# A change to a kernel

A Trainium2 kernel in Tile for eight cores. Each change is traced through the code before it is run; then its result is given, and at the end why.

## The inputs

From the reference program:

~~~python
D_MODEL = 1024
BATCH = 1
SEQ = 256
DEPTH = 1
D_MIX = 2 * D_MODEL
D_SSD = D_MIX // 2
D_SC = D_MIX - D_SSD
SSD_HEADDIM = 64
SSD_HEADS = D_SSD // SSD_HEADDIM
SSD_GROUPS = 4
SSD_HPG = SSD_HEADS // SSD_GROUPS
SSD_STATE = 128
SSD_CONV = 4
D_XBC = D_SSD + 2 * SSD_GROUPS * SSD_STATE
CHUNK = 128
SC_GROUPS = 16
SC_CONV = 3
N_META = 16
META_PAD = CHUNK - N_META
IN_COLS = D_SSD + D_XBC + SSD_HEADS + 3 * D_SC
N_EXPERT_GROUPS = 4
EXPERTS_PER_GROUP = 4
N_EXPERTS = N_EXPERT_GROUPS * EXPERTS_PER_GROUP
TOP_K = 2
D_EXPERT = 512
EPS = 1e-6
kernel_name = "hymba_ssd_shortconv_hier_moe_block"
_drawn_inputs = setup_float32
def setup_float32(seed: int = 0) -> dict:
    key = jax.random.key(0)
    ks = jax.random.split(key, 24)
    f32 = jnp.float32
    nrm = lambda k, shp, s: (jax.random.normal(k, shp, f32) * s)
    dt0 = jnp.exp(jax.random.uniform(ks[6], (DEPTH, SSD_HEADS), f32, np.log(1e-3), np.log(1e-1)))
    return {
        "x": jax.random.normal(ks[0], (BATCH, SEQ, D_MODEL), f32),
        "meta_tokens": nrm(ks[1], (N_META, D_MODEL), 1.0),
        "norm_mix": 1.0 + nrm(ks[2], (DEPTH, D_MODEL), 0.02),
        "w_in": nrm(ks[3], (DEPTH, D_MODEL, IN_COLS), D_MODEL ** -0.5),
        "ssd_conv_w": nrm(ks[4], (DEPTH, SSD_CONV, D_XBC), SSD_CONV ** -0.5),
        "ssd_conv_b": nrm(ks[5], (DEPTH, D_XBC), 0.02),
        "dt_bias": dt0 + jnp.log(-jnp.expm1(-dt0)),
        "A_log": jnp.log(jax.random.uniform(ks[7], (DEPTH, SSD_HEADS), f32, 1.0, 16.0)),
        "D_skip": 1.0 + nrm(ks[8], (DEPTH, SSD_HEADS), 0.1),
        "ssd_norm": 1.0 + nrm(ks[9], (DEPTH, D_SSD), 0.02),
        "sc_conv_w": nrm(ks[10], (DEPTH, SC_CONV, D_SC), SC_CONV ** -0.5),
        "sc_norm": 1.0 + nrm(ks[11], (DEPTH, D_SC), 0.02),
        "w_out": nrm(ks[12], (DEPTH, D_MIX, D_MODEL), D_MIX ** -0.5),
        "norm_ffn": 1.0 + nrm(ks[13], (DEPTH, D_MODEL), 0.02),
        "router_group_w": nrm(ks[14], (DEPTH, D_MODEL, N_EXPERT_GROUPS), D_MODEL ** -0.5),
        "router_group_b": nrm(ks[15], (DEPTH, N_EXPERT_GROUPS), 0.01),
        "router_expert_w": nrm(ks[16], (DEPTH, D_MODEL, N_EXPERTS), D_MODEL ** -0.5),
        "router_expert_b": nrm(ks[17], (DEPTH, N_EXPERTS), 0.01),
        "expert_w_gate": nrm(ks[18], (DEPTH, N_EXPERTS, D_MODEL, D_EXPERT), D_MODEL ** -0.5),
        "expert_w_up": nrm(ks[19], (DEPTH, N_EXPERTS, D_MODEL, D_EXPERT), D_MODEL ** -0.5),
        "expert_w_down": nrm(ks[20], (DEPTH, N_EXPERTS, D_EXPERT, D_MODEL), D_EXPERT ** -0.5),
        "norm_final": 1.0 + nrm(ks[21], (D_MODEL,), 0.02),
    }
def setup_float32(seed=0):
    import zlib
    import numpy as np
    out = dict(_drawn_inputs(seed))
    spreads = {}
    factors = {'ssd_conv_b': 2.734,
     'ssd_norm': 2.791,
     'sc_norm': 4.348,
     'norm_ffn': 3.066,
     'router_group_b': 64.0,
     'router_expert_b': 6.744,
     'norm_final': 7.586}
    for name, (base, spread) in spreads.items():
        noise = np.random.default_rng([zlib.crc32(name.encode()), seed]).standard_normal(out[name].shape)
        drawn = base * np.exp(spread * noise) if base else spread * noise
        out[name] = __import__('jax').numpy.asarray(drawn.astype(out[name].dtype))
    for name, factor in factors.items():
        out[name] = (out[name] * factor).astype(out[name].dtype)
    return out
def setup_inputs():
    return {k: jnp.asarray(v).astype(jnp.bfloat16) for k, v in setup_float32(0).items()}
~~~

## The kernel

This version passes the check below. Parts that the changes do not touch are left out, as marked.

~~~python
import numpy as np
import ml_dtypes
import concourse.bass as bass
from concourse import mybir
F32 = mybir.dt.float32
BF = mybir.dt.bfloat16
I32 = mybir.dt.int32
AF = mybir.ActivationFunctionType
# ... lines 9 to 15 stand in the diff
def _consts():
    p = np.arange(128)
    ident = np.eye(128, dtype=np.float32)
    triu = (p[:, None] <= p[None, :]).astype(np.float32)
    iota1 = np.broadcast_to(np.arange(1, 65, dtype=np.float32), (128, 64))
    kmask = np.zeros((128, 3, 2), np.float32)
    kmask[:16, 0] = 0.125
    kmask[:, 1:] = 0.125
    f32 = np.concatenate([ident, triu, iota1, kmask.reshape(128, 6)], 1)
    striu = (p[:, None] < p[None, :]).astype(np.float32)
    ones = np.ones((128, 128), np.float32)
    lim = np.where(p[:, None] <= p[None, :], 0.0, -30000.0)
    sel = np.zeros((128, 2, 32), np.float32)
    for b in range(2):
        sel[p, b, b * 16 + p % 16] = 1.0
    iz = np.zeros((128, 64), np.float32)
    iz[np.arange(32), np.arange(32)] = 1.0
    b16 = np.concatenate([ident, striu, ones, lim, sel.reshape(128, 64), iz], 1)
    return f32, b16.astype(ml_dtypes.bfloat16)
def kernel(tc, ins, outs):
    nc = tc.nc
    V, S, G, T, SP = nc.vector, nc.scalar, nc.gpsimd, nc.tensor, nc.sync
    out = outs[0]
# ... lines 39 to 52 stand in the diff
            _n[0] += 1
            return pp.tile(shape, dt, name=f"ps{_n[0]}", tag="ps")
        def st(shape, dt, name):
# ... lines 56 to 118 stand in the diff
        for e in range(2):
            SP.dma_start(out=wg[:, e], in_=ins["expert_w_gate"][0, e].rearrange("(k p) c -> p k c", p=128))
            SP.dma_start(out=wu[:, e], in_=ins["expert_w_up"][0, e].rearrange("(k p) c -> p k c", p=128))
# ... lines 122 to 134 stand in the diff
        r3 = st([128, 2, 1024], BF, "r3")
        r4 = st([128, 2, 1026], BF, "r4")
        with tc.collective(
            replica_groups=[list(range(8))],
            shared_outs=[r0[:], r1[:], U[:], r3[:], r4[:]],
# ... lines 140 to 206 stand in the diff
                T.matmul(
                    rbp[:, 16 + b * 128 : 144 + b * 128], rr[:, 1 + b : 2 + b].to_broadcast([128, 128]), identf,
                    start=True, stop=True,
                )
# ... lines 211 to 258 stand in the diff
                    T.matmul(
# ... lines 260 to 265 stand in the diff
                for kt in (1, 2):
                    V.scalar_tensor_tensor(
# ... lines 268 to 385 stand in the diff
                        T.matmul(
# ... lines 387 to 397 stand in the diff
            V.tensor_scalar(out=st4[:], in0=st4[:], scalar1=1.0 / 256, scalar2=EPS, op0=OP.mult, op1=OP.add)
            G.tensor_tensor(out=st4[:], in0=st4[:], in1=mhalf[0:32, 0:4], op=OP.pow)
            dg = st([32, 4, 32], F32, "dg")
            V.tensor_tensor(
                out=dg[:], in0=identf[0:32, 0:32].unsqueeze(1).to_broadcast([32, 4, 32]),
                in1=st4[:].unsqueeze(2).to_broadcast([32, 4, 32]), op=OP.mult,
# ... lines 404 to 418 stand in the diff
            lgp = ps([32, 21])
            for m in range(8):
                T.matmul(lgp[:, 20:21], hsq[:, m, :], onesf[:, 0:1], start=(m == 0), stop=(m == 7))
            for m in range(8):
                T.matmul(lgp[:, 0:20], hg[:, m, :], wrf[:, m, :], start=(m == 0), stop=(m == 7))
            r2 = st([32, 1], F32, "r2")
            V.tensor_scalar(out=r2[:], in0=lgp[:, 20:21], scalar1=1.0 / 1024, scalar2=EPS, op0=OP.mult, op1=OP.add)
# ... lines 426 to 432 stand in the diff
            pen = st([32, 4], F32, "pen")
            em = st([32, 16], F32, "em")
            t8 = st([32, 8], F32, "t8")
            V.tensor_reduce(out=ngm[:], in_=lg[:, 0:4], axis=AX.X, op=OP.max, negate=True)
            S.activation(gex[:], lg[:, 0:4], AF.Exp, bias=ngm[:], accum_out=gsum[:])
            gmx = st([32, 1], F32, "gmx")
            V.tensor_scalar(out=gmx[:], in0=ngm[:], scalar1=-1.0, scalar2=None, op0=OP.mult)
            V.tensor_scalar(out=pen[:], in0=lg[:, 0:4], scalar1=gmx[:], scalar2=-1e30, op0=OP.is_lt, op1=OP.mult)
            V.tensor_tensor(
                out=em[:].rearrange("p (g e) -> p g e", e=4), in0=lg[:, 4:20].rearrange("p (g e) -> p g e", e=4),
                in1=pen[:].unsqueeze(2).to_broadcast([32, 4, 4]), op=OP.add,
            )
            V.max(out=t8[:], in_=em[:])
            nm1 = st([32, 1], F32, "nm1")
            V.tensor_scalar(out=nm1[:], in0=t8[:, 0:1], scalar1=-1.0, scalar2=None, op0=OP.mult)
            eex = st([32, 16], F32, "eex")
            S.activation(eex[:], em[:], AF.Exp, bias=nm1[:])
            esum = st([32, 1], F32, "esum")
            cmb = st([32, 16], F32, "cmb")
            V.scalar_tensor_tensor(out=cmb[:], in0=em[:], scalar=t8[:, 1:2], in1=eex[:], op0=OP.is_ge, op1=OP.mult, accum_out=esum[:])
# ... lines 453 to 459 stand in the diff
                    T.transpose(hgn[:, m * 128 : m * 128 + 128], hg[:, 4 * i + m, :], identf)
                if i == 0:
# ... lines 462 to 468 stand in the diff
            for i in range(2):
                hnp = ps([32, 512])
                for m in range(4):
                    T.transpose(hnp[:, m * 128 : m * 128 + 128], hT[:, 4 * i + m, :], identf)
                S.activation(hn[:, i * 512 : i * 512 + 512], hnp[:], AF.Copy)
            selw = st([128, 2, 2], F32, "selw")
            V.tensor_copy(selw[:], U[:, :, bass.ds(pid * 2 + 1024, 2)])
            msk = st([128, 2, 2], BF, "msk")
            V.tensor_scalar(out=msk[:], in0=selw[:], scalar1=0.0, scalar2=None, op0=OP.is_gt)
            V.tensor_scalar(out=selw[:], in0=selw[:], scalar1=0.5, scalar2=None, op0=OP.mult)
            pos = ps([128, 4])
            mskf = msk[:].rearrange("p b e -> p (b e)")
            T.matmul(pos[:], striu, mskf, start=True, stop=False, skip_group_check=True)
            T.matmul(pos[:, 2:4], onesb, msk[:, 0, :], start=False, stop=True, skip_group_check=True)
            posm = st([128, 4], F32, "posm")
            V.scalar_tensor_tensor(out=posm[:], in0=pos[:], scalar=1.0, in1=mskf, op0=OP.add, op1=OP.mult)
# ... lines 485 to 499 left out
            for i in range(2):
                xp = ps([128, 4, 128])
                for m in range(4):
                    for b in range(2):
                        T.matmul(
# ... lines 505 to 507 left out
                if i == 0:
                    S.activation(Xg[:, 0:4, :], xp[:], AF.Copy)
                else:
                    V.tensor_copy(Xg[:, 4:8, :], xp[:])
            spp = ps([128, 2, 128], BF)
            for b in range(2):
                T.transpose(spp[:, b, :], Pw[:, b, :], ident)
# ... lines 515 to 517 left out
            for e in range(2):
                gp = ps([128, 4, 64])
                up = ps([128, 4, 64])
                for w, p in ((wg, gp), (wu, up)):
                    for f in range(4):
                        for m in range(8):
                            T.matmul(
# ... lines 525 to 528 left out
                S.activation(gt[:], gp[:], AF.Tanh, scale=0.5)
                V.scalar_tensor_tensor(out=gt[:], in0=gt[:], scalar=1.0, in1=gp[:], op0=OP.add, op1=OP.mult)
                V.tensor_tensor(out=H[:, e], in0=gt[:], in1=up[:], op=OP.mult)
            Y = st([128, 1024], BF, "Y")
            ypp = [ps([128, 512]) for _ in range(2)]
            for c in range(2):
                for f in range(4):
                    for e in range(2):
                        T.matmul(
                            ypp[c][e * 64 : e * 64 + 64, :], H[:, e, f, :], wd[:, e, f, c * 512 : c * 512 + 512],
                            start=(f == 0), stop=(f == 3),
                        )
                if c == 0:
                    S.activation(Y[:, 0:512], ypp[c][:], AF.Copy)
                else:
                    V.tensor_copy(Y[:, 512:1024], ypp[c][:])
            for c in range(2):
                for b in range(2):
                    op_ = ps([128, 512])
                    T.matmul(op_[:], Sc[:, b, :], Y[:, c * 512 : c * 512 + 512], start=True, stop=True)
                    if b == 0:
# ... lines 550 to 556 stand in the diff
            fsq = st([32, 2], F32, "fsq")
            fp = [ps([32, 512]) for _ in range(2)]
            for c in range(2):
                T.matmul(fp[c][:], ident[0:32, 0:32], hn[:, c * 512 : c * 512 + 512], start=True, stop=False)
                for b in range(2):
                    T.matmul(fp[c][:], selb[:, b * 32 : b * 32 + 32], r3[:, b, c * 512 : c * 512 + 512], start=False, stop=(b == 1))
                S.activation(junk[0:32, 0:512], fp[c][:], AF.Square, accum_out=fsq[:, c : c + 1])
                V.tensor_tensor(out=s4o[:, c * 512 : c * 512 + 512], in0=fp[c][:], in1=gfin[:, c * 512 : c * 512 + 512], op=OP.mult)
            fr = st([32, 1], F32, "fr")
            V.tensor_tensor(out=fr[:], in0=fsq[:, 0:1], in1=fsq[:, 1:2], op=OP.add)
            V.tensor_scalar(out=fr[:], in0=fr[:], scalar1=1.0 / 1024, scalar2=EPS, op0=OP.mult, op1=OP.add)
            G.tensor_tensor(out=fr[:], in0=fr[:], in1=mhalf[0:32, 0:1], op=OP.pow)
            V.tensor_copy(s4o[:, 1024:1025], fr[:])
# ... lines 570 to 576 stand in the diff
                V.tensor_scalar(out=fo[:, b, :], in0=r4[:, b, 0:1024], scalar1=fr4[:, b, :], scalar2=None, op0=OP.mult)
                SP.dma_start(out=out[0, b * 128 : b * 128 + 128, :], in_=fo[:, b, :])
~~~

## The check

Each version is built for the chip and then run in the instruction-level simulator with its race detector on. The run must end, and the outputs must be finite and agree with the reference within bounds. A version can fail by a data race, a semaphore race, a deadlock, NaN or inf, wrong values, a read of memory that it has not written, or a refusal by the build. The simulator fills memory that was never written with NaN and refuses most reads of bytes that still belong to an earlier tile. Tile gives a tile its slot at its first write; tiles of one tag take their slots in the order in which the code first writes them, while other ready work may be reordered; a deadlock over slots is found when the kernel is built.

## Change 1, to the kernel above

~~~diff
--- before.py
+++ after.py
@@ -9,7 +9,6 @@
 OP = mybir.AluOpType
 AX = mybir.AxisListType
 EPS = 1e-6
-DBG = False
 def input_shard_spec():
     e = (None, ("core_a", "core_b", "hbm"), None, None)
     return {"expert_w_gate": e, "expert_w_up": e, "expert_w_down": e}
@@ -39,14 +38,11 @@
     cf_np, cb_np = _consts()
     cf_dram = nc.inline_tensor(cf_np, name="cf32")
     cb_dram = nc.inline_tensor(cb_np, name="cb16")
-    def dump(name, ap):
-        if DBG:
-            d = nc.dram_tensor("dbg_" + name, list(ap.shape), ap.dtype)
-            SP.dma_start(out=d[tuple(slice(None) for _ in ap.shape)], in_=ap)
     with (
         tc.sbuf_pool(name="sb", bufs=1) as sb,
         tc.psum_pool(name="pp", bufs=8) as pp,
         nc.allow_non_contiguous_dma(reason="per-core parameter slices"),
+        tc.manual_schedule(),
     ):
         _n = [0]
         def ps(shape, dt=F32):
@@ -56,63 +52,75 @@
             return sb.tile(shape, dt, name=name)
         pid = nc.partition_id([mybir.EngineType.SP, mybir.EngineType.Pool, mybir.EngineType.DVE])
         grp = pid // 2
+        xin, w_in = ins["x"], ins["w_in"]
         xn = st([128, 2, 1024], BF, "xn")
         mt = st([16, 1024], BF, "mt")
+        nm = st([16, 128], BF, "nm")
         cf = st([128, 326], F32, "cf")
         cb = st([128, 640], BF, "cb")
-        xin, w_in = ins["x"], ins["w_in"]
-        S.dma_start(out=mt[:], in_=ins["meta_tokens"][:, :])
-        S.dma_start(out=cb[:], in_=cb_dram[:, :])
-        S.dma_start(out=cf[:], in_=cf_dram[:, :])
+        onesf = st([128, 128], F32, "onesf")
+        V.memset(onesf[:], 1.0)
+        mhalf = st([128, 8], F32, "mhalf")
+        V.memset(mhalf[:], -0.5)
+        ssq = st([128, 3], F32, "ssq")
+        V.memset(ssq[:], 1.0)
+        warm = st([128, 1], F32, "warm")
+        S.dma_start(out=cb[:, 0:128], in_=cb_dram[:, 0:128])
+        S.dma_start(out=nm[0:8, :], in_=ins["norm_mix"][0].rearrange("(r c) -> r c", c=128))
+        S.activation(warm[:], onesf[:, 0:1], AF.Exp)
         for b in range(2):
             SP.dma_start(out=xn[:, b, :], in_=xin[0, b * 128 : b * 128 + 128, :])
-        wn = st([128, 8, 258], BF, "wn")
-        wB, wC, wX, wc, wh = (st([128, 8, 128], BF, "w" + c) for c in ("B", "C", "X", "c", "h"))
+        S.dma_start(out=mt[:], in_=ins["meta_tokens"][:, :])
+        S.dma_start(out=nm[8:16, :], in_=ins["norm_ffn"][0].rearrange("(r c) -> r c", c=128))
+        S.dma_start(out=cf[:], in_=cf_dram[:, :])
+        S.dma_start(out=cb[:, 128:640], in_=cb_dram[:, 128:640])
+        wz = st([128, 8, 130], BF, "wz")
+        wB, wC, wX, wc, wh, wb = (st([128, 8, 128], BF, "w" + c) for c in ("B", "C", "X", "c", "h", "b"))
         def wcol(off, n):
             return w_in[0, :, bass.ds(off, n)].rearrange("(k p) c -> p k c", p=128)
-        SP.dma_start(out=wn[:, :, 256:258], in_=wcol(3072 + pid * 2, 2))
-        SP.dma_start(out=wn[:, :, 0:128], in_=wcol(pid * 128, 128))
-        SP.dma_start(out=wn[:, :, 128:256], in_=wcol(3088 + pid * 128, 128))
+        SP.dma_start(out=wz[:, :, 0:128], in_=wcol(pid * 128, 128))
+        SP.dma_start(out=wz[:, :, 128:130], in_=wcol(3072 + pid * 2, 2))
         SP.dma_start(out=wB[:], in_=wcol(2048 + grp * 128, 128))
         SP.dma_start(out=wC[:], in_=wcol(2560 + grp * 128, 128))
         SP.dma_start(out=wX[:], in_=wcol(1024 + pid * 128, 128))
         SP.dma_start(out=wc[:], in_=wcol(4112 + pid * 128, 128))
         SP.dma_start(out=wh[:], in_=wcol(5136 + pid * 128, 128))
-        prow = st([34, 128], BF, "prow")
-        G.dma_start(out=prow[0:8, :], in_=ins["norm_mix"][0].rearrange("(r c) -> r c", c=128))
+        SP.dma_start(out=wb[:], in_=wcol(3088 + pid * 128, 128))
+        def bc(ap, n):
+            return ap.partition_broadcast(n)
+        prow = st([18, 128], BF, "prow")
         dtb = st([128, 2], BF, "dtb")
         alog = st([128, 2], BF, "alog")
         dsk = st([128, 2], BF, "dsk")
         gss = st([128, 128], BF, "gss")
         gsc = st([128, 128], BF, "gsc")
-        def bc(ap, n):
-            return ap.partition_broadcast(n)
+        cw, cbias = ins["ssd_conv_w"], ins["ssd_conv_b"]
         G.dma_start(out=dtb[:], in_=bc(ins["dt_bias"][0, bass.ds(pid * 2, 2)], 128))
         G.dma_start(out=alog[:], in_=bc(ins["A_log"][0, bass.ds(pid * 2, 2)], 128))
-        cw, cbias = ins["ssd_conv_w"], ins["ssd_conv_b"]
         for i, off in enumerate((1024 + grp * 128, 1536 + grp * 128, pid * 128)):
-            G.dma_start(out=prow[8 + 4 * i : 12 + 4 * i, :], in_=cw[0, :, bass.ds(off, 128)])
-            G.dma_start(out=prow[20 + i : 21 + i, :], in_=cbias[0:1, bass.ds(off, 128)])
-        G.dma_start(out=prow[23:26, :], in_=ins["sc_conv_w"][0, :, bass.ds(pid * 128, 128)])
-        G.dma_start(out=prow[26:34, :], in_=ins["norm_ffn"][0].rearrange("(r c) -> r c", c=128))
+            G.dma_start(out=prow[4 * i : 4 * i + 4, :], in_=cw[0, :, bass.ds(off, 128)])
+            G.dma_start(out=prow[12 + i : 13 + i, :], in_=cbias[0:1, bass.ds(off, 128)])
+        G.dma_start(out=prow[15:18, :], in_=ins["sc_conv_w"][0, :, bass.ds(pid * 128, 128)])
         G.dma_start(out=dsk[:], in_=bc(ins["D_skip"][0, bass.ds(pid * 2, 2)], 128))
+        G.dma_start(out=gsc[:], in_=bc(ins["sc_norm"][0, bass.ds(pid * 128, 128)], 128))
         G.dma_start(out=gss[:], in_=bc(ins["ssd_norm"][0, bass.ds(pid * 128, 128)], 128))
-        G.dma_start(out=gsc[:], in_=bc(ins["sc_norm"][0, bass.ds(pid * 128, 128)], 128))
         xo = st([32, 1024], BF, "xo")
+        wr = st([128, 8, 20], BF, "wr")
+        rbias = st([32, 20], BF, "rbias")
+        gfin = st([32, 1024], BF, "gfin")
+        wo = st([128, 16, 1024], BF, "wo")
+        wov = ins["w_out"][0].rearrange("(k p) c -> p k c", p=128)
+        for i in (2, 3):
+            SP.dma_start(out=wo[:, 4 * i : 4 * i + 4, :], in_=wov[:, 4 * i : 4 * i + 4, :])
         for b in range(2):
             SP.dma_start(out=xo[b * 16 : b * 16 + 16, :], in_=xin[0, bass.ds(pid * 16 + b * 128, 16), :])
-        wr = st([128, 8, 20], BF, "wr")
         SP.dma_start(out=wr[:, :, 0:4], in_=ins["router_group_w"][0].rearrange("(k p) c -> p k c", p=128))
         SP.dma_start(out=wr[:, :, 4:20], in_=ins["router_expert_w"][0].rearrange("(k p) c -> p k c", p=128))
-        rbias = st([32, 20], BF, "rbias")
         SP.dma_start(out=rbias[:, 0:4], in_=bc(ins["router_group_b"][0], 32))
         SP.dma_start(out=rbias[:, 4:20], in_=bc(ins["router_expert_b"][0], 32))
-        gfin = st([32, 1024], BF, "gfin")
+        for i in (0, 1):
+            SP.dma_start(out=wo[:, 4 * i : 4 * i + 4, :], in_=wov[:, 4 * i : 4 * i + 4, :])
         SP.dma_start(out=gfin[:], in_=bc(ins["norm_final"][:], 32))
-        wo = st([128, 16, 1024], BF, "wo")
-        wov = ins["w_out"][0].rearrange("(k p) c -> p k c", p=128)
-        for i in (2, 3, 0, 1):
-            SP.dma_start(out=wo[:, 4 * i : 4 * i + 4, :], in_=wov[:, 4 * i : 4 * i + 4, :])
         wg = st([128, 2, 8, 512], BF, "wg")
         wu = st([128, 2, 8, 512], BF, "wu")
         wd = st([128, 2, 4, 1024], BF, "wd")
@@ -122,13 +130,9 @@
         for e in range(2):
             SP.dma_start(out=wd[:, e], in_=ins["expert_w_down"][0, e].rearrange("(k p) c -> p k c", p=128))
         identf, triu, iota1 = cf[:, 0:128], cf[:, 128:256], cf[:, 256:320]
-        kmask = cf[:, 320:326]
+        kmask = cf[:, 320:326].rearrange("p (a b) -> p a b", b=2)
         ident, striu, onesb, lim = cb[:, 0:128], cb[:, 128:256], cb[:, 256:384], cb[:, 384:512]
         selb, iz = cb[:, 512:576], cb[0:32, 576:640]
-        onesf = st([128, 128], F32, "onesf")
-        V.memset(onesf[:], 1.0)
-        mhalf = st([128, 8], F32, "mhalf")
-        V.memset(mhalf[:], -0.5)
         r0 = st([32, 8, 128], F32, "r0")
         r1 = st([32, 8, 129], F32, "r1")
         U = st([128, 2, 1040], BF, "U")
@@ -140,67 +144,109 @@
             sems=5,
         ) as cc:
             sems = cc.sems
-            pcp = ps([128, 34], BF)
-            T.transpose(pcp[:], prow[:], ident[0:34, 0:34])
-            pc = st([128, 34], F32, "pc")
-            V.tensor_copy(pc[:], pcp[:])
-            gm = pc[:, 0:8]
-            ssq = st([128, 3], F32, "ssq")
-            V.memset(ssq[:], 1.0)
             s3 = st([128, 2, 1024], BF, "s3")
             junk, junk2 = s3[:, 0, :], s3[:, 1, :]
+            gmp = ps([128, 16], BF)
+            T.transpose(gmp[:], nm[:], ident[0:16, 0:16])
+            gm = st([128, 16], F32, "gm")
+            V.tensor_copy(gm[:], gmp[:])
+            V.scalar_tensor_tensor(
+                out=junk2[0:16, :], in0=mt[:], scalar=1.0, in1=mt[:], op0=OP.mult, op1=OP.mult,
+                accum_out=ssq[0:16, 0:1],
+            )
+            S.activation(junk, xn[:, 0, :], AF.Square, accum_out=ssq[:, 1:2])
             uh = st([128, 8, 272], BF, "uh")
             ul = st([128, 8, 272], BF, "ul")
-            mp = ps([128, 8, 16], BF)
-            for k in range(8):
-                T.transpose(mp[:, k, :], mt[:, k * 128 : k * 128 + 128], ident[0:16, 0:16])
             mg = st([128, 8, 16], F32, "mg")
-            V.tensor_tensor(out=mg[:], in0=mp[:], in1=gm.unsqueeze(2).to_broadcast([128, 8, 16]), op=OP.mult)
-            V.tensor_copy(uh[:, :, 0:16], mg[:])
-            V.tensor_tensor(out=ul[:, :, 0:16], in0=mg[:], in1=uh[:, :, 0:16], op=OP.subtract)
-            for k0 in (0, 3, 6):
-                n = min(3, 8 - k0)
-                tp = ps([128, 3, 256], BF)
-                for k in range(n):
-                    for b in range(2):
+            for k0 in (0, 4):
+                tp = ps([128, 4, 256], BF)
+                for b in range(2):
+                    for k in range(4):
                         T.transpose(
-                            tp[:, k, b * 128 : b * 128 + 128],
-                            xn[:, b, (k0 + k) * 128 : (k0 + k) * 128 + 128],
-                            ident,
-                        )
-                for k in range(n):
+                            tp[:, k, b * 128 : b * 128 + 128], xn[:, b, (k0 + k) * 128 : (k0 + k) * 128 + 128], ident,
+                        )
+                for k in range(4):
                     kk = k0 + k
                     S.activation(uh[:, kk, 16:272], tp[:, k, :], AF.Copy, scale=gm[:, kk : kk + 1])
                     V.scalar_tensor_tensor(
                         out=ul[:, kk, 16:272], in0=tp[:, k, :], scalar=gm[:, kk : kk + 1],
                         in1=uh[:, kk, 16:272], op0=OP.mult, op1=OP.subtract,
                     )
-            for b in range(2):
-                S.activation(junk, xn[:, b, :], AF.Square, accum_out=ssq[:, 1 + b : 2 + b])
-            V.scalar_tensor_tensor(
-                out=junk2[0:16, :], in0=mt[:], scalar=1.0, in1=mt[:], op0=OP.mult, op1=OP.mult,
-                accum_out=ssq[0:16, 0:1],
-            )
+            mp = ps([128, 8, 16], BF)
+            for k in range(8):
+                T.transpose(mp[:, k, :], mt[:, k * 128 : k * 128 + 128], ident[0:16, 0:16])
+            V.tensor_tensor(out=mg[:], in0=mp[:], in1=gm[:, 0:8].unsqueeze(2).to_broadcast([128, 8, 16]), op=OP.mult)
+            V.tensor_copy(uh[:, :, 0:16], mg[:])
+            V.tensor_tensor(out=ul[:, :, 0:16], in0=mg[:], in1=uh[:, :, 0:16], op=OP.subtract)
+            S.activation(junk, xn[:, 1, :], AF.Square, accum_out=ssq[:, 2:3])
             rr = st([128, 3], F32, "rr")
             rh = st([128, 3], F32, "rh")
             V.tensor_scalar(out=ssq[:], in0=ssq[:], scalar1=1.0 / 1024, scalar2=EPS, op0=OP.mult, op1=OP.add)
             G.tensor_tensor(out=rr[:], in0=ssq[:], in1=mhalf[:, 0:3], op=OP.pow)
-            V.tensor_scalar(out=rh[:], in0=rr[:], scalar1=0.5, scalar2=None, op0=OP.mult)
-            natP = [ps([128, 258]) for _ in range(2)]
-            for b in range(2):
-                for k in range(8):
+            G.tensor_scalar(out=rh[:], in0=rr[:], scalar1=0.5, scalar2=None, op0=OP.mult)
+            zP = [ps([128, 130]) for _ in range(2)]
+            for k in range(8):
+                for b in range(2):
                     for i, u in enumerate((uh, ul)):
                         T.matmul(
-                            natP[b][:], u[:, k, 16 + b * 128 : 144 + b * 128], wn[:, k, :],
+                            zP[b][:], u[:, k, 16 + b * 128 : 144 + b * 128], wz[:, k, :],
                             start=(k == 0 and i == 0), stop=(k == 7 and i == 1),
                         )
             dtm = ps([128, 2])
             for k in range(8):
                 for i, u in enumerate((uh, ul)):
                     T.matmul(
-                        dtm[:], u[:, k, 0:128], wn[:, k, 256:258],
+                        dtm[:], u[:, k, 0:128], wz[:, k, 128:130],
                         start=(k == 0 and i == 0), stop=(k == 7 and i == 1),
                     )
+            pcp = ps([128, 18], BF)
+            T.transpose(pcp[:], prow[:], ident[0:18, 0:18])
+            pc = st([128, 18], F32, "pc")
+            V.tensor_copy(pc[:], pcp[:])
+            taps = [[pc[:, 4 * i + j : 4 * i + j + 1] for j in range(4)] for i in range(3)]
+            cbi = [pc[:, 12 + i : 13 + i] for i in range(3)]
+            sct = [pc[:, 15 + j : 16 + j] for j in range(3)]
+            def proj(w, n0=0):
+                p = ps([128, 272])
+                for k in range(8):
+                    for i, u in enumerate((uh, ul)):
+                        T.matmul(
+                            p[:, n0:272], w[:, k, :], u[:, k, n0:272],
+                            start=(k == 0 and i == 0), stop=(k == 7 and i == 1),
+                        )
+                return p
+            v = [st([128, 275], F32, f"v{i}") for i in range(3)]
+            for i in range(3):
+                V.memset(v[i][:, 0:3], 0.0)
+            dtv = st([128, 3, 2], F32, "dtv")
+            negA = st([128, 2], F32, "negA")
+            sp1 = st([128, 3, 2], F32, "sp1")
+            sp2 = st([128, 3, 2], F32, "sp2")
+            dtk = st([128, 3, 2], F32, "dtk")
+            dA = st([128, 3, 2], F32, "dA")
+            S.activation(negA[:], alog[:], AF.Exp)
+            V.tensor_scalar(out=negA[:], in0=negA[:], scalar1=-8.0, scalar2=None, op0=OP.mult)
+            for kt in range(3):
+                src = dtm[:] if kt == 0 else zP[kt - 1][:, 128:130]
+                V.scalar_tensor_tensor(
+                    out=dtv[:, kt, :], in0=src, scalar=rr[:, kt : kt + 1], in1=dtb[:], op0=OP.mult, op1=OP.add,
+                )
+            V.scalar_tensor_tensor(out=sp1[:], in0=dtv[:], scalar=-1.0, in1=dtv[:], op0=OP.mult, op1=OP.min)
+            zt = st([128, 2, 128], F32, "zt")
+            zs = st([128, 2, 128], F32, "zs")
+            sz = st([128, 2, 128], F32, "sz")
+            S.activation(sp1[:], sp1[:], AF.Exp)
+            for b in range(2):
+                S.activation(zt[:, b, :], zP[b][:, 0:128], AF.Tanh, scale=rh[:, 1 + b : 2 + b])
+            S.activation(sp2[:], sp1[:], AF.Ln, bias=1.0)
+            for b in range(2):
+                S.activation(zs[:, b, :], zP[b][:, 0:128], AF.Copy, scale=rh[:, 1 + b : 2 + b])
+            V.scalar_tensor_tensor(out=dtk[:], in0=dtv[:], scalar=0.0, in1=sp2[:], op0=OP.max, op1=OP.add)
+            V.tensor_tensor(out=dtk[:], in0=dtk[:], in1=kmask, op=OP.mult)
+            V.tensor_tensor(out=dA[:], in0=dtk[:], in1=negA[:].unsqueeze(1).to_broadcast([128, 3, 2]), op=OP.mult)
+            G.tensor_tensor(out=sz[:], in0=zt[:], in1=zs[:], op=OP.mult)
+            G.tensor_tensor(out=sz[:], in0=sz[:], in1=zs[:], op=OP.add)
+            pB = proj(wB)
             rbp = ps([128, 272])
             T.matmul(rbp[:, 0:16], rr[:, 0:1].to_broadcast([128, 128]), identf[:, 0:16], start=True, stop=True)
             for b in range(2):
@@ -211,48 +257,27 @@
             rb = st([128, 272], F32, "rb")
             rb2 = st([128, 272], F32, "rb2")
             S.activation(rb[:], rbp[:], AF.Copy)
-            V.tensor_tensor(out=rb2[:], in0=rb[:], in1=rb[:], op=OP.mult)
-            def proj(w, n0=0):
-                p = ps([128, 272])
-                for k in range(8):
-                    for i, u in enumerate((uh, ul)):
-                        T.matmul(
-                            p[:, n0:272], w[:, k, :], u[:, k, n0:272],
-                            start=(k == 0 and i == 0), stop=(k == 7 and i == 1),
-                        )
-                return p
-            dtv = st([128, 3, 2], F32, "dtv")
-            for kt in range(3):
-                src = dtm[:] if kt == 0 else natP[kt - 1][:, 256:258]
-                V.scalar_tensor_tensor(
-                    out=dtv[:, kt, :], in0=src, scalar=rr[:, kt : kt + 1] if kt else rr[:, 0:1],
-                    in1=dtb[:], op0=OP.mult, op1=OP.add,
-                )
-            negA = st([128, 2], F32, "negA")
-            S.activation(negA[:], alog[:], AF.Exp)
-            V.tensor_scalar(out=negA[:], in0=negA[:], scalar1=-8.0, scalar2=None, op0=OP.mult)
-            sp1 = st([128, 3, 2], F32, "sp1")
-            sp2 = st([128, 3, 2], F32, "sp2")
-            dtk = st([128, 3, 2], F32, "dtk")
-            dA = st([128, 3, 2], F32, "dA")
-            V.scalar_tensor_tensor(out=sp1[:], in0=dtv[:], scalar=-1.0, in1=dtv[:], op0=OP.mult, op1=OP.min)
-            S.activation(sp1[:], sp1[:], AF.Exp)
-            S.activation(sp2[:], sp1[:], AF.Ln, bias=1.0)
-            V.scalar_tensor_tensor(out=dtk[:], in0=dtv[:], scalar=0.0, in1=sp2[:], op0=OP.max, op1=OP.add)
-            V.tensor_tensor(out=dtk[:], in0=dtk[:], in1=kmask.rearrange("p (a b) -> p a b", b=2), op=OP.mult)
-            V.tensor_tensor(out=dA[:], in0=dtk[:], in1=negA[:].unsqueeze(1).to_broadcast([128, 3, 2]), op=OP.mult)
-            dump("dtk", dtk[:])
-            dump("dA", dA[:])
+            G.tensor_tensor(out=rb2[:], in0=rb[:], in1=rb[:], op=OP.mult)
+            acc = [st([128, 272], F32, f"acc{i}") for i in range(3)]
+            th = [st([128, 272], F32, f"th{i}") for i in range(3)]
+            xbc = [st([128, 272], F32, f"xbc{i}") for i in range(3)]
+            def conv(i, p):
+                V.tensor_tensor(out=v[i][:, 3:275], in0=p[:], in1=rb[:], op=OP.mult)
+                S.activation(acc[i][:], v[i][:, 3:275], AF.Identity, scale=taps[i][3], bias=cbi[i])
+                for j in (2, 1, 0):
+                    V.scalar_tensor_tensor(
+                        out=acc[i][:], in0=v[i][:, j : j + 272], scalar=taps[i][j], in1=acc[i][:], op0=OP.mult, op1=OP.add,
+                    )
+                S.activation(th[i][:], acc[i][:], AF.Tanh, scale=0.5)
+            def silu2(i):
+                V.scalar_tensor_tensor(out=xbc[i][:], in0=th[i][:], scalar=1.0, in1=acc[i][:], op0=OP.add, op1=OP.mult)
+            B2, C2, X2 = xbc
+            conv(0, pB)
+            pC = proj(wC)
             cs = ps([128, 12])
             dA6 = dA[:].rearrange("p a b -> p (a b)")
             T.matmul(cs[:, 0:6], triu, dA6, start=True, stop=True)
             T.matmul(cs[:, 6:12], onesf[:], dA6, start=True, stop=True)
-            csb = st([128, 12], F32, "csb")
-            V.tensor_copy(csb[:], cs[:])
-            dd = st([128, 3, 2], F32, "dd")
-            V.tensor_tensor(out=dd[:].rearrange("p a b -> p (a b)"), in0=csb[:, 6:12], in1=csb[:, 0:6], op=OP.subtract)
-            de = st([128, 2], F32, "de")
-            V.tensor_tensor(out=de[:], in0=dd[:, 0, :], in1=csb[:, 8:10], op=OP.add)
             ar = ps([128, 2, 256])
             for h in range(2):
                 for kt in (1, 2):
@@ -260,6 +285,14 @@
                         ar[:, h, (kt - 1) * 128 : kt * 128], dA[:, kt, h : h + 1].to_broadcast([128, 128]), triu,
                         start=True, stop=True,
                     )
+            csb = st([128, 12], F32, "csb")
+            dd = st([128, 3, 2], F32, "dd")
+            de = st([128, 2], F32, "de")
+            V.tensor_copy(csb[:], cs[:])
+            V.tensor_tensor(out=dd[:].rearrange("p a b -> p (a b)"), in0=csb[:, 6:12], in1=csb[:, 0:6], op=OP.subtract)
+            V.tensor_tensor(out=de[:], in0=dd[:, 0, :], in1=csb[:, 8:10], op=OP.add)
+            silu2(0)
+            conv(1, pC)
             L = st([128, 2, 640], F32, "L")
             Ld = st([128, 2, 256], F32, "Ld")
             for h in range(2):
@@ -268,118 +301,101 @@
                         out=Ld[:, h, (kt - 1) * 128 : kt * 128], in0=ar[:, h, (kt - 1) * 128 : kt * 128],
                         scalar=csb[:, 2 * kt + h : 2 * kt + h + 1], in1=lim, op0=OP.subtract, op1=OP.min,
                     )
-                S.activation(L[:, h, 0:128], Ld[:, h, 0:128], AF.Exp)
+            pX = proj(wX)
+            silu2(1)
+            for h in range(2):
                 S.activation(L[:, h, 128:256], ar[:, h, 128:256], AF.Exp, bias=dd[:, 1, h : h + 1])
-                S.activation(L[:, h, 256:384], Ld[:, h, 128:256], AF.Exp)
                 S.activation(L[:, h, 384:512], ar[:, h, 0:128], AF.Exp, bias=dd[:, 0, h : h + 1])
                 S.activation(L[:, h, 512:640], ar[:, h, 128:256], AF.Exp, bias=de[:, h : h + 1])
-            zt = st([128, 2, 128], F32, "zt")
-            zs = st([128, 2, 128], F32, "zs")
-            sz = st([128, 2, 128], F32, "sz")
-            bs = st([128, 2, 128], F32, "bs")
-            for b in range(2):
-                S.activation(zt[:, b, :], natP[b][:, 0:128], AF.Tanh, scale=rh[:, 1 + b : 2 + b])
-                V.tensor_scalar(out=zs[:, b, :], in0=natP[b][:, 0:128], scalar1=rh[:, 1 + b : 2 + b], scalar2=None, op0=OP.mult)
-                S.activation(bs[:, b, :], natP[b][:, 128:256], AF.Copy, scale=rr[:, 1 + b : 2 + b])
-            V.scalar_tensor_tensor(out=sz[:], in0=zt[:], scalar=1.0, in1=zs[:], op0=OP.add, op1=OP.mult)
-            xbc = []
-            for i, w in enumerate((wB, wC, wX)):
-                p = proj(w)
-                v = st([128, 275], F32, f"v{i}")
-                acc = st([128, 272], F32, f"acc{i}")
-                th = st([128, 272], F32, f"th{i}")
-                o = st([128, 272], F32, f"xbc{i}")
-                V.memset(v[:, 0:3], 0.0)
-                V.tensor_tensor(out=v[:, 3:275], in0=p[:], in1=rb[:], op=OP.mult)
-                cwk = [pc[:, 8 + 4 * i + j : 9 + 4 * i + j] for j in range(4)]
-                S.activation(acc[:], v[:, 3:275], AF.Identity, scale=cwk[3], bias=pc[:, 20 + i : 21 + i])
-                for j in (2, 1, 0):
-                    V.scalar_tensor_tensor(out=acc[:], in0=v[:, j : j + 272], scalar=cwk[j], in1=acc[:], op0=OP.mult, op1=OP.add)
-                S.activation(th[:], acc[:], AF.Tanh, scale=0.5)
-                V.scalar_tensor_tensor(out=o[:], in0=th[:], scalar=1.0, in1=acc[:], op0=OP.add, op1=OP.mult)
-                xbc.append(o)
-            B2, C2, X2 = xbc
-            dump("B2", B2[:])
-            dump("C2", C2[:])
-            dump("X2", X2[:])
+            S.activation(L[:, :, 0:128], Ld[:, :, 0:128], AF.Exp)
+            S.activation(L[:, :, 256:384], Ld[:, :, 128:256], AF.Exp)
+            conv(2, pX)
             cb1 = ps([128, 384])
             cb2 = ps([128, 256])
             T.matmul(cb1[:, 0:256], B2[:, 16:144], C2[:, 16:272], start=True, stop=True)
             T.matmul(cb1[:, 256:384], B2[:, 144:272], C2[:, 144:272], start=True, stop=True)
             T.matmul(cb2[:], B2[:, 0:128], C2[:, 16:272], start=True, stop=True)
+            silu2(2)
+            M = st([128, 2, 640], F32, "M")
+            V.tensor_tensor(out=M[:, :, 0:384], in0=cb1[:].unsqueeze(1).to_broadcast([128, 2, 384]), in1=L[:, :, 0:384], op=OP.mult)
+            V.tensor_tensor(out=M[:, :, 384:640], in0=cb2[:].unsqueeze(1).to_broadcast([128, 2, 256]), in1=L[:, :, 384:640], op=OP.mult)
+            pcc = proj(wc)
             xtp = ps([128, 3, 128])
             for kt, c0 in enumerate((0, 16, 144)):
                 T.transpose(xtp[:, kt, :], X2[:, c0 : c0 + 128], identf)
-            xnt = st([128, 3, 128], F32, "xnt")
-            S.activation(xnt[:], xtp[:], AF.Copy)
-            M = st([128, 2, 640], F32, "M")
+            xdt = st([128, 3, 128], F32, "xdt")
+            xD = st([128, 2, 128], F32, "xD")
+            D2 = st([128, 2], F32, "D2")
+            G.tensor_scalar(out=D2[:], in0=dsk[:], scalar1=0.5, scalar2=None, op0=OP.mult)
             for h in range(2):
-                for src, lo, hi, kt in ((cb1[:, 0:256], 0, 256, 1), (cb1[:, 256:384], 256, 384, 2), (cb2[:], 384, 640, 0)):
-                    V.scalar_tensor_tensor(
-                        out=M[:, h, lo:hi], in0=src, scalar=dtk[:, kt, h : h + 1], in1=L[:, h, lo:hi],
-                        op0=OP.mult, op1=OP.mult,
-                    )
+                hs = slice(h * 64, h * 64 + 64)
+                for kt in range(3):
+                    S.activation(xdt[:, kt, hs], xtp[:, kt, hs], AF.Copy, scale=dtk[:, kt, h : h + 1])
+            for h in range(2):
+                hs = slice(h * 64, h * 64 + 64)
+                S.activation(xD[:, :, hs], xtp[:, 1:3, hs], AF.Copy, scale=D2[:, h : h + 1])
+            phh = proj(wh)
+            vc = st([128, 272], F32, "vc")
+            V.tensor_tensor(out=vc[:], in0=pcc[:], in1=rb2[:], op=OP.mult)
+            V.tensor_tensor(out=vc[:], in0=vc[:], in1=phh[:], op=OP.mult)
+            sv = st([128, 256], F32, "sv")
+            S.activation(sv[:], vc[:, 16:272], AF.Copy, scale=sct[2])
+            for j in (1, 0):
+                V.scalar_tensor_tensor(out=sv[:], in0=vc[:, 14 + j : 270 + j], scalar=sct[j], in1=sv[:], op0=OP.mult, op1=OP.add)
             yp = ps([128, 2, 128])
             for h in range(2):
                 for qt, blks in enumerate((((384, 0), (0, 1)), ((512, 0), (128, 1), (256, 2)))):
                     for i, (o, kt) in enumerate(blks):
                         T.matmul(
-                            yp[:, qt, h * 64 : h * 64 + 64], M[:, h, o : o + 128], xnt[:, kt, h * 64 : h * 64 + 64],
+                            yp[:, qt, h * 64 : h * 64 + 64], M[:, h, o : o + 128], xdt[:, kt, h * 64 : h * 64 + 64],
                             start=(i == 0), stop=(i == len(blks) - 1),
                         )
-            D2 = st([128, 2], F32, "D2")
-            V.tensor_scalar(out=D2[:], in0=dsk[:], scalar1=0.5, scalar2=None, op0=OP.mult)
+            bP = ps([128, 2, 128])
+            for b in range(2):
+                for k in range(8):
+                    for i, u in enumerate((uh, ul)):
+                        T.matmul(
+                            bP[:, b, :], u[:, k, 16 + b * 128 : 144 + b * 128], wb[:, k, :],
+                            start=(k == 0 and i == 0), stop=(k == 7 and i == 1),
+                        )
+            svp = ps([128, 2, 128])
+            for b in range(2):
+                T.transpose(svp[:, b, :], sv[:, b * 128 : b * 128 + 128], identf)
             y1 = st([128, 2, 128], F32, "y1")
-            for h in range(2):
-                hs = slice(h * 64, h * 64 + 64)
-                V.scalar_tensor_tensor(
-                    out=y1[:, :, hs], in0=xnt[:, 1:3, hs], scalar=D2[:, h : h + 1], in1=yp[:, :, hs],
-                    op0=OP.mult, op1=OP.add,
-                )
+            s1 = st([128, 2, 129], F32, "s1")
+            V.tensor_tensor(out=y1[:], in0=yp[:], in1=xD[:], op=OP.add)
             V.tensor_tensor(out=y1[:], in0=y1[:], in1=sz[:], op=OP.mult)
-            s1 = st([128, 2, 129], F32, "s1")
             for b in range(2):
                 S.activation(junk[:, 0:128], y1[:, b, :], AF.Square, accum_out=s1[:, b, 128:129])
             V.tensor_tensor(out=s1[:, :, 0:128], in0=y1[:], in1=gss[:].unsqueeze(1).to_broadcast([128, 2, 128]), op=OP.mult)
-            dump("y1", y1[:])
-            pcc = proj(wc)
-            vc = st([128, 272], F32, "vc")
-            V.tensor_tensor(out=vc[:], in0=pcc[:], in1=rb2[:], op=OP.mult)
-            phh = proj(wh)
-            V.tensor_tensor(out=vc[:], in0=vc[:], in1=phh[:], op=OP.mult)
-            sv = st([128, 256], F32, "sv")
-            S.activation(sv[:], vc[:, 16:272], AF.Copy, scale=pc[:, 25:26])
-            for j in (1, 0):
-                V.scalar_tensor_tensor(out=sv[:], in0=vc[:, 14 + j : 270 + j], scalar=pc[:, 23 + j : 24 + j], in1=sv[:], op0=OP.mult, op1=OP.add)
-            svp = ps([128, 2, 128])
-            for b in range(2):
-                T.transpose(svp[:, b, :], sv[:, b * 128 : b * 128 + 128], identf)
+            bs = st([128, 2, 128], F32, "bs")
+            for b in range(2):
+                S.activation(bs[:, b, :], bP[:, b, :], AF.Copy, scale=rr[:, 1 + b : 2 + b])
             ysc = st([128, 2, 128], F32, "ysc")
             V.tensor_tensor(out=ysc[:], in0=svp[:], in1=bs[:], op=OP.mult)
-            ysq = st([128, 256], F32, "ysq")
-            S.activation(ysq[:], ysc[:].rearrange("p b c -> p (b c)"), AF.Square)
             s4 = st([128, 4], F32, "s4")
-            V.tensor_reduce(out=s4[:], in_=ysq[:].rearrange("p (g c) -> p g c", c=64), axis=AX.X, op=OP.add)
+            for b in range(2):
+                for g in range(2):
+                    S.activation(
+                        junk[:, 128 + g * 64 : 192 + g * 64], ysc[:, b, g * 64 : g * 64 + 64], AF.Square,
+                        accum_out=s4[:, 2 * b + g : 2 * b + g + 1],
+                    )
+            s0 = st([128, 2, 128], F32, "s0")
+            V.tensor_tensor(out=ysc[:], in0=ysc[:], in1=gsc[:].unsqueeze(1).to_broadcast([128, 2, 128]), op=OP.mult)
             V.tensor_scalar(out=s4[:], in0=s4[:], scalar1=1.0 / 64, scalar2=EPS, op0=OP.mult, op1=OP.add)
+            n1 = cc.remote_dma_broadcast_einops(r1[:], s1[:], remote_sem=sems[1], rearrange="R (S a) b f -> S (b a) R f", sizes={"a": 16})
+            cc.wait_inc(sems[1], n1, acquire=[r1[:]])
             G.tensor_tensor(out=s4[:], in0=s4[:], in1=mhalf[:, 0:4], op=OP.pow)
-            s0 = st([128, 2, 128], F32, "s0")
             V.tensor_tensor(
-                out=ysc[:].rearrange("p b (g c) -> p (b g) c", c=64), in0=ysc[:].rearrange("p b (g c) -> p (b g) c", c=64),
+                out=s0[:].rearrange("p b (g c) -> p (b g) c", c=64), in0=ysc[:].rearrange("p b (g c) -> p (b g) c", c=64),
                 in1=s4[:].unsqueeze(2).to_broadcast([128, 4, 64]), op=OP.mult,
             )
-            V.tensor_tensor(out=s0[:], in0=ysc[:], in1=gsc[:].unsqueeze(1).to_broadcast([128, 2, 128]), op=OP.mult)
-            dump("s0", s0[:])
             n0 = cc.remote_dma_broadcast_einops(r0[:], s0[:], remote_sem=sems[0], rearrange="R (S a) b f -> S (b a) R f", sizes={"a": 16})
             cc.wait_inc(sems[0], n0, acquire=[r0[:]])
-            n1 = cc.remote_dma_broadcast_einops(r1[:], s1[:], remote_sem=sems[1], rearrange="R (S a) b f -> S (b a) R f", sizes={"a": 16})
-            cc.wait_inc(sems[1], n1, acquire=[r1[:]])
             hp = ps([128, 8, 64])
             for m in range(8):
                 T.matmul(hp[:, m, :], xo[:, m * 128 : m * 128 + 128], iz, start=(m == 0), stop=False, skip_group_check=True)
             yT = st([128, 16, 64], BF, "yT")
-            def split(p, k0):
-                S.activation(yT[:, k0 : k0 + 8, 0:32], p[:], AF.Copy)
-                V.tensor_tensor(out=yT[:, k0 : k0 + 8, 32:64], in0=p[:], in1=yT[:, k0 : k0 + 8, 0:32], op=OP.subtract)
             def wout(k0, last):
                 for k in range(k0, k0 + 8):
                     for m in range(8):
@@ -387,11 +403,6 @@
                             hp[:, m, :], wo[:, k, m * 128 : m * 128 + 128], yT[:, k, :],
                             start=False, stop=(last and k == k0 + 7), skip_group_check=True,
                         )
-            scp = ps([128, 8, 32])
-            for r in range(8):
-                T.transpose(scp[:, r, :], r0[:, r, :], identf[0:32, 0:32])
-            split(scp, 8)
-            wout(8, False)
             st4 = st([32, 4], F32, "st4")
             r1v = r1[:].rearrange("p (g e) f -> p g e f", e=2)
             V.tensor_tensor(out=st4[:], in0=r1v[:, :, 0, 128], in1=r1v[:, :, 1, 128], op=OP.add)
@@ -404,15 +415,30 @@
             )
             sdp = ps([128, 8, 32])
             for r in range(8):
-                T.matmul(sdp[:, r, :], r1[:, r, 0:128], dg[:, r // 2, :], start=True, stop=True)
-            split(sdp, 0)
+                T.transpose(sdp[:, r, :], r1[:, r, 0:128], identf[0:32, 0:32])
+            rgp = ps([128, 4, 32])
+            T.matmul(rgp[:], onesf[0:32, :], dg[:].rearrange("p g t -> p (g t)"), start=True, stop=True)
+            rgb = st([128, 4, 32], F32, "rgb")
+            S.activation(rgb[:], rgp[:], AF.Copy)
+            yn = st([128, 8, 32], F32, "yn")
+            V.tensor_tensor(
+                out=yn[:].rearrange("p (g e) t -> p g e t", e=2), in0=sdp[:].rearrange("p (g e) t -> p g e t", e=2),
+                in1=rgb[:].unsqueeze(2).to_broadcast([128, 4, 2, 32]), op=OP.mult,
+            )
+            S.activation(yT[:, 0:8, 0:32], yn[:], AF.Copy)
+            V.tensor_tensor(out=yT[:, 0:8, 32:64], in0=yn[:], in1=yT[:, 0:8, 0:32], op=OP.subtract)
+            scp = ps([128, 8, 32])
+            for r in range(8):
+                T.transpose(scp[:, r, :], r0[:, r, :], identf[0:32, 0:32])
+            S.activation(yT[:, 8:16, 0:32], scp[:], AF.Copy)
+            V.tensor_tensor(out=yT[:, 8:16, 32:64], in0=scp[:], in1=yT[:, 8:16, 0:32], op=OP.subtract)
+            wout(8, False)
             wout(0, True)
             hT = st([128, 8, 32], F32, "hT")
             V.tensor_reduce(out=hT[:], in_=hp[:].rearrange("p m (s t) -> p m t s", s=2), axis=AX.X, op=OP.add)
-            dump("hT", hT[:])
             hg = st([128, 8, 32], F32, "hg")
             hsq = st([128, 8, 32], F32, "hsq")
-            V.tensor_tensor(out=hg[:], in0=hT[:], in1=pc[:, 26:34].unsqueeze(2).to_broadcast([128, 8, 32]), op=OP.mult)
+            V.tensor_tensor(out=hg[:], in0=hT[:], in1=gm[:, 8:16].unsqueeze(2).to_broadcast([128, 8, 32]), op=OP.mult)
             S.activation(hsq[:], hT[:], AF.Square)
             wrf = st([128, 8, 20], F32, "wrf")
             V.tensor_copy(wrf[:], wr[:])
@@ -426,7 +452,6 @@
             G.tensor_tensor(out=r2[:], in0=r2[:], in1=mhalf[0:32, 0:1], op=OP.pow)
             lg = st([32, 20], F32, "lg")
             V.scalar_tensor_tensor(out=lg[:], in0=lgp[:, 0:20], scalar=r2[:], in1=rbias[:], op0=OP.mult, op1=OP.add)
-            dump("lg", lg[:])
             ngm = st([32, 1], F32, "ngm")
             gsum = st([32, 1], F32, "gsum")
             gex = st([32, 4], F32, "gex")
@@ -453,7 +478,6 @@
             V.tensor_tensor(out=esum[:], in0=esum[:], in1=gsum[:], op=OP.mult)
             V.reciprocal(esum[:], esum[:])
             s2 = st([32, 1040], BF, "s2")
-            V.tensor_scalar(out=s2[:, 1024:1040], in0=cmb[:], scalar1=esum[:], scalar2=None, op0=OP.mult)
             for i in range(2):
                 hgn = ps([32, 512])
                 for m in range(4):
@@ -462,7 +486,7 @@
                     S.activation(s2[:, 0:512], hgn[:], AF.Copy, scale=r2[:])
                 else:
                     V.tensor_scalar(out=s2[:, 512:1024], in0=hgn[:], scalar1=r2[:], scalar2=None, op0=OP.mult)
-            dump("s2", s2[:])
+            V.tensor_scalar(out=s2[:, 1024:1040], in0=cmb[:], scalar1=esum[:], scalar2=None, op0=OP.mult)
             n2 = cc.remote_dma_broadcast_einops(U[:], s2[:], remote_sem=sems[2], repeat="R (b a) f -> S (R a) b f", sizes={"a": 16})
             cc.wait_inc(sems[2], n2, acquire=[U[:]])
             hn = st([32, 1024], BF, "hn")
@@ -550,7 +574,6 @@
                         S.activation(s3[:, b, c * 512 : c * 512 + 512], op_[:], AF.Copy)
                     else:
                         V.tensor_copy(s3[:, b, c * 512 : c * 512 + 512], op_[:])
-            dump("s3", s3[:])
             n3 = cc.remote_dma_broadcast_einops(r3[:], s3[:], remote_sem=sems[3], rearrange="R (S a) b f -> S (R a) b f", sizes={"a": 16})
             cc.wait_inc(sems[3], n3, acquire=[r3[:]])
             s4o = st([32, 1026], BF, "s4o")
@@ -570,7 +593,7 @@
             V.tensor_tensor(out=s4o[:, 1025:1026], in0=fr[:], in1=s4o[:, 1024:1025], op=OP.subtract)
             n4 = cc.remote_dma_broadcast_einops(r4[:], s4o[:], remote_sem=sems[4], repeat="R (b a) f -> S (R a) b f", sizes={"a": 16})
             cc.wait_inc(sems[4], n4, acquire=[r4[:]])
-            fo = st([128, 2, 1024], BF, "fo")
+            fo = xn
             fr4 = st([128, 2, 1], F32, "fr4")
             V.tensor_tensor(out=fr4[:], in0=r4[:, :, 1024:1025], in1=r4[:, :, 1025:1026], op=OP.add)
             for b in range(2):
~~~

### Trace

1. The hunks, in order.
   - `DBG` and `dump` go, and `tc.manual_schedule()` is entered.
   - Prologue: new `nm` [16,128] and `warm`; `onesf`, `mhalf`, `ssq` move up; `cb` is loaded in two DMAs; `wn` splits into `wz` [128,8,130] and `wb`; `prow` shrinks from 34 rows to 18; loads are reordered.
   - `kmask` is reshaped once.
   - Front: `gmp`, two `tp` tiles of four blocks, `zP`, and `pcp` later.
   - Middle: convolutions interleaved with projections; the `dtk` factor moves from `M` to `xdt`; new `xD`; the b projection becomes `bP`; `s4` comes from `accum_out`.
   - Exchange: `n1` before `n0`; `sdp` becomes transposes, with new `rgp`, `rgb`, `yn`.
   - Tail: `gm[:, 8:16]`, the weight write to `s2` moved, `fo = xn`.

2. Names and rows. `nm[0:8]` gets norm_mix and `nm[8:16]` norm_ffn, so the transposed `gm` has norm_mix in 0:8 and norm_ffn in 8:16; `hg` reads 8:16. In `prow`, i=0 writes rows 0:4 and 12, i=1 4:8 and 13, i=2 8:12 and 14; rows 15:18 are the short convolution. `taps[2][3]` is column 11, `cbi[2]` 14, `sct[2]` 17. All 18 rows are written. Are all columns of `cb` written? 0:128 and 128:640 together make 640. `wz` gets 0:128 (z) and 128:130 (dt, offset 3072), `wb` offset 3088, the old ranges. No reader of `natP`, `xnt` or `pc[:, 26:34]` survives on a printed line. Lines 485 to 499 are left out and unchanged, so their names cannot be checked.

3. PSUM slots, tag `ps`, eight buffers. Under a fixed program order, does any first write come before the last read of the tile eight earlier? First writes: 1 gmp, 2 tp, 3 tp, 4 mp, 5 zP0, 6 zP1, 7 dtm, 8 pcp, 9 pB, 10 rbp, 11 pC, 12 cs, 13 ar, 14 pX, 15 cb1, 16 cb2, 17 pcc, 18 xtp, 19 phh, 20 yp, 21 bP, 22 svp, 23 hp, 24 sdp, 25 rgp, 26 scp, 27 lgp, 28 and 29 hgn, 30 and 31 hnp.
   - 9 follows the copy into `gm`.
   - 13 `ar`: the last reader of zP0 is the `zs` copy, written before `pB = proj(wB)`.
   - 17: pB is read in `conv(0, pB)`, earlier.
   - 19: pC is read in `conv(1, pC)`, earlier.
   - 21 `bP`: `ar` is last read by the `L[:, h, 512:640]` activation, earlier.
   - 22: pX is read in `conv(2, pX)`; 23: cb1 is read by the first `M` product.
   - 25 `rgp`: pcc is read into `vc`; 26: xtp is read into `xD`.
   - 31: `hp` is read by the `hT` reduce, earlier.
   Every release lies ahead of its claim in program order, so the written order is itself a schedule that completes.

4. Bank sizes and accumulation. `tp` is 4·256·2 = 2048 bytes, exactly one bank. `zP0` and `zP1` accumulate interleaved but in separate banks. `bP` holds two groups in one bank: does b=1's start flag spoil b=0? It clears bits, not data, as the Trainium skill's page on PSUM states, and b=0 has run all 16 matmuls first. `hp` is opened by the `iz` matmuls with start only at m=0; the transposes and `rgp` that now follow go to other banks, and `wout(8, False)` then `wout(0, True)` end with stop at k=7.

5. First block scaling. Old `M` carried `dtk[:, kt, h]` per key partition. `yp` pairs offsets 384 and 512 with kt 0, 0 and 128 with kt 1, 256 with kt 2. `xdt[:, kt, hs]` has the same keys on its partitions, so the product agrees. For kt=0, partitions 16 and up were zeroed through `M`; now `M` is unmasked there. Can it be inf against a zero? `kmask` makes `dA` zero there, so `dd[:, 0]` is a sum of nonpositive terms and the exponential is at most 1. `ssq` rows 16 and up are 1.0 from the memset, so `rr` is about 32 and finite. `xdt` is 0 there and 0 times a finite value is 0.

6. Other arithmetic. `sz = zt*zs + zs` equals `(zt+1)*zs`. `xD` is `X2*D2` and `y1 = yp + xD` as before. `sv` uses `sct[2]` on 16:272, `sct[1]` on 15:271, `sct[0]` on 14:270. `s4` column 2b+g sums 64 squares, the order that `s0`'s `(b g)` view uses. The squares read `ysc` before V multiplies it by `gsc` in place; Tile orders that write after the reads.

7. Operands on engines. The new GpSimd operations (`rh`, `rb2`, `sz`, `D2`) touch SBUF only. `M`, `y1` and `yn` take one PSUM input each. `yn` has free dims 4, 2, 32, three per operand, which fits the 3-D patterns that the Trainium skill's page on DVE scalar operands gives for this form. `Ld[:, :, 0:128]` is written for both heads before the merged exponential.

8. The normalisation. `dg[t, g, t']` is the identity times `st4[t, g]`; `onesf[0:32, :]` sums over t, so every partition of `rgp` holds `st4[t', g]` at g·32+t'. `rgb.unsqueeze(2)` repeats it over e, matching the old `dg[:, r // 2, :]`. Is an output viewed [128,4,32] with a moving operand [32,128] refused? Both have 128 free elements, contiguous; no printed line shows a shape check that would refuse it, though none settles it either.

9. Exchange. Each core sends `n1` and waits, then sends `n0` and waits. All cores share the program, and `s1` is written without any read of r0 or r1, so each send precedes the waits it serves. The `pow` on `s4` after the `sems[1]` wait may be delayed; `n1` does not need it. Each semaphore has one count, and `acquire` names the tile. `r0` is read by `scp` after its wait.

10. Reuse and space. `fo = xn`: xn's readers are the `tp` transposes and two Squares, long before; shape and dtype match, and the output waits on `r4`. `junk` is overwritten only by squares until `s3` is filled. Removing `fo` (4096 bytes), `wn` (4128) and `ysq` (1024) outweighs `wz` (2080), `wb` (2048), `xD`, `yn` (1024 each), `rgb` (512) and small tiles.

11. Weighing. No fault was found. The riskiest new access is PSUM slot reuse under the fixed order, closed by the `zs` copies standing before `pB` and by `bP` replacing the old late read of `natP`. The residual doubt is the `rgp` operand shape and the builder's handling of the manual order. The forecast is a pass.

Verdict before the run: it passes the check (chance of passing: 82 in 100).

### Result

The version passed the check.

## Why change 1 passed

A near version was refused by the build:

~~~text
ValueError: Not enough space for pool "sb" with 208.875 kb per partition, max_allocated=0 in MemoryType.SB. There was 207.8740234375 kb per partition left
Pool allocated at kernel.py:50
~~~

From that version to this one:

~~~diff
--- before.py
+++ after.py
@@ -594,5 +594,5 @@
             n4 = cc.remote_dma_broadcast_einops(r4[:], s4o[:], remote_sem=sems[4], repeat="R (b a) f -> S (R a) b f", sizes={"a": 16})
             cc.wait_inc(sems[4], n4, acquire=[r4[:]])
-            fo = st([128, 2, 1024], BF, "fo")
+            fo = xn
             fr4 = st([128, 2, 1], F32, "fr4")
             V.tensor_tensor(out=fr4[:], in0=r4[:, :, 1024:1025], in1=r4[:, :, 1025:1026], op=OP.add)
~~~

The space in pool `sb` decides this case. The pool has `bufs=1`, and every `st` call makes a separately named tile, so their sizes add up. The near version differs only in `fo = st([128, 2, 1024], BF, "fo")`, and the message asks for 208.875 KiB where 207.8740234375 KiB is left: 213888 bytes against 212863, over by 1025. That tile is 2·1024·2 = 4096 bytes per partition. `fo = xn` removes it, giving 209792 bytes, or 204.875 KiB, with 3071 to spare.

The growth comes from this change: `wz` and `wb` (2080 + 2048) only replace `wn` (4128), while `xD`, `yn`, `rgb` and `nm` add 2816 bytes against the 1024 of `ysq`.

The alias could have broken data instead. `xn` has the same shape and dtype, and its readers, the transposes into `tp` and the two Squares, come long before; Tile orders the write to `fo` after them. The pass agrees with this.

The limit comes from the message; the Trainium skill's SBUF page gives about 208 KiB, which fits. In the kernel before this change `fo` was its own tile and fitted, because the additions were absent.

On a chip. No chip run of this version is shown, and a pass in the simulator leaves that open.

The trace in hindsight. Step 10 decided it: "Removing `fo` (4096 bytes)" is the saving that the near run needs, though the step did not see that the build fails without it. Step 11 ranked "PSUM slot reuse under the fixed order" as riskiest; the near run shows space instead.

Step 9 is false: "sends `n1` and waits, then sends `n0` and waits". `cc.wait_inc` here executes nothing and holds no engine; later accesses of `r1` or `r0` wait. So "The `pow` on `s4` after the `sems[1]` wait may be delayed" is false too: it touches neither buffer.

Step 7 guessed that three free dims match the page's 3-D patterns; the page does not say whether the partition counts. The pass settles that the build accepts this, and step 8's `rgp` shape.

To carry over. When a change adds tiles to a `bufs=1` SBUF pool that is nearly full, add up the growth in bytes, and check that any tile reused to make room, as in `fo = xn`, matches in shape and dtype and has its last reader before the new write.
